# Final residual and layer norm: residual added on the TensorEngine for four row tiles, statistics and centering read from PSUM

A Trainium2 kernel in raw Bass, reviewed for correctness before it was run.

## The reference

~~~python
import jax, jax.numpy as jnp
from jax import lax
import numpy as np
D_MODEL = 1024
BATCH = 1
SEQ = 1024
DEPTH = 1
DEC_BATCH = 1
DEC_SEQ = 32
PAST_LEN = 256
CHUNK = 64
MEM_LEN = 256
HG_HEADS = 4
HG_DIM = 128
HG_WIDTH = HG_HEADS * HG_DIM
FX_HEADS = 8
FX_DIM = 64
FX_WIDTH = FX_HEADS * FX_DIM
MIX_WIDTH = HG_WIDTH + FX_WIDTH
IN_COLS = 4 * HG_WIDTH + 3 * FX_WIDTH + FX_HEADS
Q_BLOCK = 128
XA_HEADS = 4
XA_DIM = D_MODEL // XA_HEADS
N_GROUPS = 4
EXPERTS_PER_GROUP = 8
N_EXPERTS = N_GROUPS * EXPERTS_PER_GROUP
TOP_K = 2
D_EXPERT = 512
ROW_BLOCK = 128
LN_EPS = 1e-5
RMS_EPS = 1e-6
DN_ALPHA = (2 * DEPTH) ** 0.25
DN_BETA = (8 * DEPTH) ** -0.25
kernel_name = 'hymba_style_hgrn2_fox_hmoe_stream_step'
F32 = jnp.float32
def layer_norm(x, g, b):
    xf = x.astype(F32)
    xc = xf - jnp.mean(xf, axis=-1, keepdims=True)
    var = jnp.mean(xc * xc, axis=-1, keepdims=True)
    y = xc * lax.rsqrt(var + LN_EPS) * g.astype(F32) + b.astype(F32)
    return y.astype(x.dtype)
def split_projection(h):
    bounds = np.cumsum([HG_WIDTH] * 4 + [FX_WIDTH] * 3).tolist()
    return jnp.split(h, bounds, axis=-1)
def hgrn2_inputs(zq, zf, zi, lb):
    bsz, L, _ = zq.shape
    def heads(t):
        return t.astype(F32).reshape(bsz, L, HG_HEADS, HG_DIM).transpose(0, 2, 1, 3)
    zf = zf.astype(F32)
    lb = lb.astype(F32)
    logf = jnp.log(lb + (1.0 - lb) * jax.nn.sigmoid(zf))
    k = (1.0 - lb) * jax.nn.sigmoid(-zf)
    return heads(zq), heads(k), heads(zi), heads(logf)
def hgrn2_chunk(S0, q, k, v, logf):
    L = q.shape[2]
    b = jnp.cumsum(logf, axis=2)
    causal = jnp.tril(jnp.ones((L, L), dtype=bool))
    diff = b[:, :, :, None, :] - b[:, :, None, :, :]
    decay = jnp.exp(jnp.where(causal[:, :, None], diff, -jnp.inf))
    scores = jnp.einsum('bhtd,bhsd,bhtsd->bhts', q, k, decay)
    o = (jnp.einsum('bhtd,bhde->bhte', q * jnp.exp(b), S0)
         + jnp.einsum('bhts,bhse->bhte', scores, v))
    b_end = b[:, :, -1]
    S_new = (jnp.exp(b_end)[..., None] * S0
             + jnp.einsum('bhsd,bhse->bhde', k * jnp.exp(b_end[:, :, None] - b), v))
    return S_new, o
def hgrn2_prompt(q, k, v, logf):
    bsz, H, S, d = q.shape
    nc = S // CHUNK
    def chunks(t):
        return jnp.moveaxis(t.reshape(bsz, H, nc, CHUNK, t.shape[-1]), 2, 0)
    S0 = jnp.zeros((bsz, H, HG_DIM, HG_DIM), F32)
    S_fin, o = lax.scan(lambda s, c: hgrn2_chunk(s, *c), S0,
                        (chunks(q), chunks(k), chunks(v), chunks(logf)))
    return S_fin, jnp.moveaxis(o, 0, 2).reshape(bsz, H, S, d)
def hgrn2_readout(o, zg, gain):
    bsz, H, L, d = o.shape
    o = o.transpose(0, 2, 1, 3)
    o = o * lax.rsqrt(jnp.mean(o * o, axis=-1, keepdims=True) + RMS_EPS) * gain.astype(F32).reshape(H, d)
    y = o.reshape(bsz, L, H * d) * jax.nn.silu(zg.astype(F32))
    return y.astype(zg.dtype)
def fox_inputs(zq, zk, zv, zf, fbias):
    bsz, L, _ = zq.shape
    def heads(t):
        return t.reshape(bsz, L, FX_HEADS, FX_DIM)
    logf = jax.nn.log_sigmoid(zf.astype(F32) + fbias.astype(F32))
    return heads(zq), heads(zk), heads(zv), logf
def fox_attend(q, k, v, dq, dk, q_pos, k_pos):
    s = jnp.einsum('bqhd,bkhd->bhqk', q, k).astype(F32) * (FX_DIM ** -0.5)
    s = s + dq.transpose(0, 2, 1)[..., None] - dk.transpose(0, 2, 1)[:, :, None, :]
    s = jnp.where(k_pos[None, :] <= q_pos[:, None], s, -jnp.inf)
    p = jax.nn.softmax(s, axis=-1)
    return jnp.einsum('bhqk,bkhd->bqhd', p.astype(v.dtype), v)
def fox_prompt(q, k, v, logf):
    bsz, S, H, d = q.shape
    D = jnp.cumsum(logf, axis=1)
    k_pos = jnp.arange(S)
    def block(i):
        start = i * Q_BLOCK
        qb = lax.dynamic_slice_in_dim(q, start, Q_BLOCK, axis=1)
        db = lax.dynamic_slice_in_dim(D, start, Q_BLOCK, axis=1)
        return fox_attend(qb, k, v, db, D, start + jnp.arange(Q_BLOCK), k_pos)
    o = lax.map(block, jnp.arange(S // Q_BLOCK))
    return jnp.moveaxis(o, 0, 1).reshape(bsz, S, H * d)
def fox_sample(q, k, v, logf, ck, cv, clogf):
    bsz, L, H, d = q.shape
    P = ck.shape[1]
    k_all = jnp.concatenate([ck.astype(k.dtype), k], axis=1)
    v_all = jnp.concatenate([cv.astype(v.dtype), v], axis=1)
    D = jnp.cumsum(jnp.concatenate([clogf.astype(F32), logf], axis=1), axis=1)
    o = fox_attend(q, k_all, v_all, D[:, P:], D, P + jnp.arange(L), jnp.arange(P + L))
    return o.reshape(bsz, L, H * d)
def memory_kv(mem, wk, wv):
    bsz, M, _ = mem.shape
    return ((mem @ wk).reshape(bsz, M, XA_HEADS, XA_DIM),
            (mem @ wv).reshape(bsz, M, XA_HEADS, XA_DIM))
def memory_attend(x, mk, mv, wq, wo):
    bsz, L, _ = x.shape
    q = (x @ wq).reshape(bsz, L, XA_HEADS, XA_DIM)
    s = jnp.einsum('blhd,bmhd->bhlm', q, mk.astype(q.dtype)).astype(F32) * (XA_DIM ** -0.5)
    p = jax.nn.softmax(s, axis=-1)
    o = jnp.einsum('bhlm,bmhd->blhd', p.astype(x.dtype), mv.astype(x.dtype))
    return o.reshape(bsz, L, D_MODEL) @ wo
def hier_moe(x, p):
    bsz, L, D = x.shape
    T = bsz * L
    xt = x.reshape(T, D)
    rows = jnp.arange(T)
    lg = (xt @ p['w_group']).astype(F32) + p['b_group'].astype(F32)
    pg = jax.nn.softmax(lg, axis=-1)
    g_sel = jnp.argmax(lg, axis=-1).astype(jnp.int32)
    le = ((xt @ p['w_expert']).astype(F32) + p['b_expert'].astype(F32)).reshape(T, N_GROUPS, EXPERTS_PER_GROUP)
    top_v, top_i = lax.top_k(le[rows, g_sel], TOP_K)
    gate = jax.nn.softmax(top_v, axis=-1) * pg[rows, g_sel][:, None]
    eid = g_sel[:, None] * EXPERTS_PER_GROUP + top_i.astype(jnp.int32)
    A = T * TOP_K
    e_flat = eid.reshape(A)
    tok_flat = jnp.repeat(jnp.arange(T, dtype=jnp.int32), TOP_K)
    gate_flat = gate.reshape(A)
    order = jnp.argsort(e_flat)
    e_s, tok_s, gate_s = e_flat[order], tok_flat[order], gate_flat[order]
    counts = jnp.bincount(e_flat, length=N_EXPERTS)
    starts = jnp.cumsum(counts) - counts
    padded = (counts + ROW_BLOCK - 1) // ROW_BLOCK * ROW_BLOCK
    pend = jnp.cumsum(padded)
    pstart = pend - padded
    dest = pstart[e_s] + (jnp.arange(A) - starts[e_s])
    n_blocks = -(-A // ROW_BLOCK) + N_EXPERTS
    P = n_blocks * ROW_BLOCK
    tok_pad = jnp.zeros((P,), jnp.int32).at[dest].set(tok_s)
    gate_pad = jnp.zeros((P,), F32).at[dest].set(gate_s)
    blk_e = jnp.minimum(jnp.searchsorted(pend, jnp.arange(n_blocks) * ROW_BLOCK, side='right'),
                        N_EXPERTS - 1)
    xb = xt[tok_pad].reshape(n_blocks, ROW_BLOCK, D)
    w_gate, w_up, w_down = p['w_gate'], p['w_up'], p['w_down']
    def expert_block(args):
        xr, e = args
        h = jax.nn.silu(xr @ w_gate[e]) * (xr @ w_up[e])
        return h @ w_down[e]
    yb = lax.map(expert_block, (xb, blk_e)).reshape(P, D)
    y = jnp.zeros((T, D), F32).at[tok_pad].add(yb.astype(F32) * gate_pad[:, None])
    return y.astype(x.dtype).reshape(bsz, L, D)
def token_mixer_prompt(x, p):
    zq, zf, zi, zg, fq, fk, fv, ff = split_projection(x @ p['w_in'])
    hq, hk, hv, hlogf = hgrn2_inputs(zq, zf, zi, p['lb'])
    state, o = hgrn2_prompt(hq, hk, hv, hlogf)
    q, k, v, logf = fox_inputs(fq, fk, fv, ff, p['fbias'])
    y = jnp.concatenate([hgrn2_readout(o, zg, p['hg_g']), fox_prompt(q, k, v, logf)], axis=-1) @ p['w_out']
    return y, k, v, logf.astype(x.dtype), state.astype(x.dtype)
def token_mixer_sample(x, ck, cv, clogf, S0, p):
    zq, zf, zi, zg, fq, fk, fv, ff = split_projection(x @ p['w_in'])
    hq, hk, hv, hlogf = hgrn2_inputs(zq, zf, zi, p['lb'])
    state, o = hgrn2_chunk(S0.astype(F32), hq, hk, hv, hlogf)
    q, k, v, logf = fox_inputs(fq, fk, fv, ff, p['fbias'])
    y = jnp.concatenate([hgrn2_readout(o, zg, p['hg_g']),
                         fox_sample(q, k, v, logf, ck, cv, clogf)], axis=-1) @ p['w_out']
    return y, k, v, logf.astype(x.dtype), state.astype(x.dtype)
def post_mixer(x, mix, mk, mv, p):
    x = layer_norm(DN_ALPHA * x + mix, p['ln1_g'], p['ln1_b'])
    x = layer_norm(DN_ALPHA * x + memory_attend(x, mk, mv, p['xa_wq'], p['xa_wo']), p['ln2_g'], p['ln2_b'])
    return layer_norm(DN_ALPHA * x + hier_moe(x, p), p['ln3_g'], p['ln3_b'])
def setup_inputs(seed: int = 0) -> dict:
    key = jax.random.key(seed)
    ks = jax.random.split(key, 32)
    def nrm(k, shape, scale=1.0):
        return jax.random.normal(k, shape, F32) * scale
    return {
        'x_prompt': nrm(ks[0], (BATCH, SEQ, D_MODEL)),
        'x_sample': nrm(ks[1], (DEC_BATCH, DEC_SEQ, D_MODEL)),
        'cache_fox_k': nrm(ks[2], (DEPTH, DEC_BATCH, PAST_LEN, FX_HEADS, FX_DIM)),
        'cache_fox_v': nrm(ks[3], (DEPTH, DEC_BATCH, PAST_LEN, FX_HEADS, FX_DIM)),
        'cache_fox_logf': jax.nn.log_sigmoid(3.0 + nrm(ks[4], (DEPTH, DEC_BATCH, PAST_LEN, FX_HEADS))),
        'state_hgrn': nrm(ks[5], (DEPTH, DEC_BATCH, HG_HEADS, HG_DIM, HG_DIM), 0.3),
        'cache_mem_k': nrm(ks[6], (DEPTH, DEC_BATCH, MEM_LEN, XA_HEADS, XA_DIM)),
        'cache_mem_v': nrm(ks[7], (DEPTH, DEC_BATCH, MEM_LEN, XA_HEADS, XA_DIM)),
        'mem_prompt': nrm(ks[8], (BATCH, MEM_LEN, D_MODEL)),
        'w_in': nrm(ks[9], (DEPTH, D_MODEL, IN_COLS), D_MODEL ** -0.5),
        'fox_fbias': 3.0 + nrm(ks[10], (DEPTH, FX_HEADS), 0.1),
        'hgrn_lb': nrm(ks[11], (DEPTH + 1, HG_WIDTH), 0.1),
        'hgrn_norm_g': 1.0 + nrm(ks[12], (DEPTH, HG_WIDTH), 0.02),
        'w_out': nrm(ks[13], (DEPTH, MIX_WIDTH, D_MODEL), MIX_WIDTH ** -0.5 * DN_BETA),
        'ln1_g': 1.0 + nrm(ks[14], (DEPTH, D_MODEL), 0.02),
        'ln1_b': nrm(ks[15], (DEPTH, D_MODEL), 0.02),
        'xa_wq': nrm(ks[16], (DEPTH, D_MODEL, D_MODEL), D_MODEL ** -0.5),
        'xa_wk': nrm(ks[17], (DEPTH, D_MODEL, D_MODEL), D_MODEL ** -0.5),
        'xa_wv': nrm(ks[18], (DEPTH, D_MODEL, D_MODEL), D_MODEL ** -0.5),
        'xa_wo': nrm(ks[19], (DEPTH, D_MODEL, D_MODEL), D_MODEL ** -0.5 * DN_BETA),
        'ln2_g': 1.0 + nrm(ks[20], (DEPTH, D_MODEL), 0.02),
        'ln2_b': nrm(ks[21], (DEPTH, D_MODEL), 0.02),
        'moe_w_group': nrm(ks[22], (DEPTH, D_MODEL, N_GROUPS), D_MODEL ** -0.5),
        'moe_b_group': nrm(ks[23], (DEPTH, N_GROUPS), 0.01),
        'moe_w_expert': nrm(ks[24], (DEPTH, D_MODEL, N_EXPERTS), D_MODEL ** -0.5),
        'moe_b_expert': nrm(ks[25], (DEPTH, N_EXPERTS), 0.01),
        'moe_w_gate': nrm(ks[26], (DEPTH, N_EXPERTS, D_MODEL, D_EXPERT), D_MODEL ** -0.5),
        'moe_w_up': nrm(ks[27], (DEPTH, N_EXPERTS, D_MODEL, D_EXPERT), D_MODEL ** -0.5),
        'moe_w_down': nrm(ks[28], (DEPTH, N_EXPERTS, D_EXPERT, D_MODEL), D_EXPERT ** -0.5 * DN_BETA),
        'ln3_g': 1.0 + nrm(ks[29], (DEPTH, D_MODEL), 0.02),
        'ln3_b': nrm(ks[30], (DEPTH, D_MODEL), 0.02),
    }
def reference(x_prompt, x_sample, cache_fox_k, cache_fox_v, cache_fox_logf, state_hgrn,
              cache_mem_k, cache_mem_v, mem_prompt, w_in, fox_fbias, hgrn_lb, hgrn_norm_g,
              w_out, ln1_g, ln1_b, xa_wq, xa_wk, xa_wv, xa_wo, ln2_g, ln2_b, moe_w_group,
              moe_b_group, moe_w_expert, moe_b_expert, moe_w_gate, moe_w_up, moe_w_down,
              ln3_g, ln3_b):
    lb_all = jnp.cumsum(jax.nn.softmax(hgrn_lb.astype(F32), axis=0), axis=0)
    xp, xs = x_prompt, x_sample
    fkp, fvp, flp, hsp, mkp_l, mvp_l = [], [], [], [], [], []
    fks, fvs, fls, hss = [], [], [], []
    for l in range(DEPTH):
        p = {'w_in': w_in[l], 'fbias': fox_fbias[l], 'lb': lb_all[l], 'hg_g': hgrn_norm_g[l],
             'w_out': w_out[l], 'ln1_g': ln1_g[l], 'ln1_b': ln1_b[l], 'xa_wq': xa_wq[l],
             'xa_wo': xa_wo[l], 'ln2_g': ln2_g[l], 'ln2_b': ln2_b[l],
             'w_group': moe_w_group[l], 'b_group': moe_b_group[l], 'w_expert': moe_w_expert[l],
             'b_expert': moe_b_expert[l], 'w_gate': moe_w_gate[l], 'w_up': moe_w_up[l],
             'w_down': moe_w_down[l], 'ln3_g': ln3_g[l], 'ln3_b': ln3_b[l]}
        mix_p, kp, vp, lfp, sp = token_mixer_prompt(xp, p)
        mkp, mvp = memory_kv(mem_prompt, xa_wk[l], xa_wv[l])
        xp = post_mixer(xp, mix_p, mkp, mvp, p)
        mix_s, ks_, vs_, lfs, ss = token_mixer_sample(xs, cache_fox_k[l], cache_fox_v[l],
                                                      cache_fox_logf[l], state_hgrn[l], p)
        xs = post_mixer(xs, mix_s, cache_mem_k[l], cache_mem_v[l], p)
        fkp.append(kp); fvp.append(vp); flp.append(lfp); hsp.append(sp)
        mkp_l.append(mkp); mvp_l.append(mvp)
        fks.append(ks_); fvs.append(vs_); fls.append(lfs); hss.append(ss)
    return (xp, xs, jnp.stack(fkp), jnp.stack(fvp), jnp.stack(flp), jnp.stack(hsp),
            jnp.stack(mkp_l), jnp.stack(mvp_l), jnp.stack(fks), jnp.stack(fvs), jnp.stack(fls),
            jnp.stack(hss))
_drawn_inputs = setup_inputs
def setup_inputs(seed=0):
    import zlib
    import numpy as np
    out = dict(_drawn_inputs(seed))
    spreads = {}
    factors = {'cache_fox_logf': 26.277,
     'hgrn_norm_g': 12.657,
     'moe_b_group': 16.849,
     'moe_b_expert': 19.756,
     'ln3_g': 8.519,
     'ln3_b': 8.076}
    for name, (base, spread) in spreads.items():
        noise = np.random.default_rng([zlib.crc32(name.encode()), seed]).standard_normal(out[name].shape)
        drawn = base * np.exp(spread * noise) if base else spread * noise
        out[name] = __import__('jax').numpy.asarray(drawn.astype(out[name].dtype))
    for name, factor in factors.items():
        out[name] = (out[name] * factor).astype(out[name].dtype)
    return out
~~~

## The kernel before

This version passed the check below.

Parts that the change does not touch are left out, as marked.

~~~python
import numpy as np
import concourse.bass as bass
from concourse import mybir
from contextlib import ExitStack
F32 = mybir.dt.float32
I32 = mybir.dt.int32
U32 = mybir.dt.uint32
ALU = mybir.AluOpType
ACT = mybir.ActivationFunctionType
AX = mybir.AxisListType
P = 128
D = 1024
KD = D // P
SEQ, DEC = 1024, 32
T = SEQ + DEC
NT = (T + P - 1) // P
PAST, MEM = 256, 256
HH, HD = 4, 128
FH, FD = 8, 64
XH, XD = 4, 256
G, EG = 4, 8
NE = G * EG
DE = 512
KE = DE // P
C = 96
NS = C // 32
NOVER = (2 * T) // C
NB = NE + NOVER
ALPHA = 2.0 ** 0.25
LN_EPS, RMS_EPS = 1e-5, 1e-6
BANK = 512
BIG = 1.0e30
FAR = 65536.0
KX = FD + 2
ROUND = 1.5 * 2.0 ** 23
CLAMP = 80.0
THIRD = T // 3
TQ = T // 4
C_HG, C_FX = HH * HD, FH * FD
# ... lines 40 to 43 left out
def build(nc, io):
    ctx = ExitStack()
    with ctx:
        def sem(name):
            return ctx.enter_context(nc.semaphore(name))
        NCONST = 2000
        consts = ctx.enter_context(nc.sbuf_tensor("consts", [P, NCONST], F32))
# ... lines 51 to 94 left out
        ARENA = 51200
        arena = ctx.enter_context(nc.sbuf_tensor("arena", [P, ARENA], F32))
        XT, W, MIX = 0, KD * T, KD * T + 8192
        R = MIX + KD * T
        def at(a, n):
            assert a + n <= ARENA, (a, n)
            return arena[:, a:a + n]
# ... lines 102 to 117 left out
        fo = view(R + 24576, "a n", a=2, n=C_FX)
        zeros = at(R + 24576, D)
        fk = view(MIX, "t n", t=NT, n=C_FX)
        ffz = at(MIX + 4608, T)
        ffe = at(MIX + 4608 + T, T)
        fflf = at(MIX + 4608 + 2 * T, T)
        small = MIX + 4608 + 3 * T
        lfc = at(small, PAST)
        dc = at(small + PAST, PAST)
        lfc_in = view(small + 2 * PAST, "t n", t=2, n=FH)
        probs = [view(MIX, "a n", a=a, n=2 * D // a) for a in (4, 2)]
# ... lines 129 to 133 left out
        hA = [view(a, "i t", i=5, t=T) for a in (R + 8832, R + 14112)]
        tmp = at(R + 19392, T)
        scT = view(R + 20448, "a t", a=3, t=P)
        keT = view(R + 20832, "a t", a=3, t=P)
        states = view(R + 23552, "a c e", a=2, c=10, e=HD)
        Q_IN, K_IN, Q_ALL, MIDDLE, K_END = range(5)
        x1 = view(R, "t n", t=NT, n=D)
        ln_par = view(R + 9216, "i n", i=4, n=D)
        mkT = view(R + 13312, "g j m", g=2, j=8, m=MEM)
# ... lines 143 to 153 left out
        x2T = view(XT + 6144, "a b t", a=2, b=8, t=P)
        x2 = x1
        EXP = [0, 12288]
        gu = [view(a, "m k n", m=2, k=KD, n=DE) for a in EXP]
# ... lines 158 to 163 left out
        sg = view(R + 17408, "s n", s=NS, n=P)
        ln3_par = view(R + 17920, "i n", i=2, n=D)
        rt = [R + 23552]
        def route(names, **n):
# ... lines 168 to 181 left out
        gsel = route("t n", t=NT, n=G)
        big = [route("t n", t=NT, n=NE) for _ in range(4)]
        products = view(rt[0] - 3 * NT * NE, "k n", k=2 * NT, n=NE)
        chosen = route("k t n", k=2, t=NT, n=NE)
        first, second = chosen[:, 0], chosen[:, 1]
        vals = route("i t", i=18, t=NT)
        assert rt[0] <= R + 23552
        rt[0] = R + 19968
        overs = route("i e", i=4, e=NE)
        over3 = route("j e", j=NOVER, e=NE)
        gates = route("n a", n=NB, a=NS)
        tokq = route("n a", n=NB, a=NS)
        none_q = route("n a", n=NB, a=NS)
        assert rt[0] <= R + 21504
        rt[0] = R + 13312
        pick = route("k t r", k=2, t=NT, r=C)
        place = route("k t n", k=2, t=NT, n=2 * NB)
        assert rt[0] <= R + 17408
        g1 = view(0, "t n", t=NT, n=D)
        g2 = view(NT * D, "t n", t=NT, n=D)
        scrap = at(R + 9216, D)
        TAIL = [NT - 1] + list(range(NT - 1))
        psum = ctx.enter_context(nc.psum_tensor("psum", [P, 8 * BANK], F32))
        x2_dram = nc.dram_tensor("x2_rows", [T, D], F32, kind="Internal").ap()
        y_dram = nc.dram_tensor("y_blocks", [NB * C, D], F32, kind="Internal").ap()
        pe_done = sem("pe_done")
        evac = {"act": sem("act_evac"), "dve": sem("dve_evac"), "gate": sem("gate_evac")}
        x_loaded = [sem(f"x_loaded{i}") for i in range(4)]
        w_loaded = [sem(f"w_loaded{i}") for i in range(2)]
        par_loaded = sem("par_loaded")
        cache_loaded = sem("cache_loaded")
        consts_ready = sem("consts_ready")
        pool_chain, dve_chain, act_chain = sem("pool_chain"), sem("dve_chain"), sem("act_chain")
        out_done = sem("out_done")
        fk_out = sem("fk_out")
        zeros_ready, zeros_out = sem("zeros_ready"), sem("zeros_out")
        ones_rows = sem("ones_rows")
        ff_bias_added, ff_nabs, ff_exped, ff_logged = (sem(n) for n in ("ff_bias_added", "ff_nabs", "ff_exped", "ff_logged"))
        logf_ready, decay_ready, decay_placed = sem("logf_ready"), sem("decay_ready"), sem("decay_placed")
        fmax_ready, fo_ready = sem("fmax_ready"), sem("fo_ready")
        lb_exped, lb_maxed, lb_ready = sem("lb_exped"), sem("lb_maxed"), sem("lb_ready")
        f_ready, f_logged, b_ready = (sem(n) for n in ("f_ready", "f_logged", "b_ready"))
        k_ready = sem("k_ready")
# ... lines 225 to 232 left out
        sq_ready, rms_ready, hg_ready = sem("sq_ready"), sem("rms_ready"), sem("hg_ready")
        ro_ready, gated = sem("ro_ready"), sem("gated")
        res_loaded = [sem(f"res_loaded{i}") for i in range(2)]
        lnp_loaded, ln3_loaded = sem("lnp_loaded"), sem("ln3_loaded")
        pre_ln, var_ready, rstd_ready, normed, ln_ready = (sem(n) for n in ("pre_ln", "var_ready", "rstd_ready", "normed", "ln_ready"))
        mem_rows_loaded, mem_loaded, mem_out = sem("mem_rows_loaded"), sem("mem_loaded"), sem("mem_out")
        xmax_ready, xexp_ready, xp_ready = sem("xmax_ready"), sem("xexp_ready"), sem("xp_ready")
        x2_stored = sem("x2_stored")
        route_exped, route_sum, masks_ready = (sem(n) for n in ("route_exped", "route_sum", "masks_ready"))
        pick_ready, tables_ready = sem("pick_ready"), sem("tables_ready")
        places_ready, row_ready = sem("places_ready"), sem("row_ready")
        wg_in, wu_in, wd_in = ([sem(f"{n}_in{i}") for i in range(2)] for n in ("wg", "wu", "wd"))
        xe_in = [sem(f"xe_in{i}") for i in range(2)]
        y_out = [sem(f"y_out{i}") for i in range(4)]
        gu_done, y_done = sem("gu_done"), sem("y_done")
        g_exp, xt_ready, h_ready, y_ready = (sem(n) for n in ("g_exp", "xt_ready", "h_ready", "y_ready"))
        gate_ready = sem("gate_ready")
        o_w, o_down, o_x = ([sem(f"{n}{i}") for i in range(2)] for n in ("o_w", "o_down", "o_x"))
        o_xt, o_gu, o_h, o_dn, o_y = (sem(n) for n in ("o_xt", "o_gu", "o_h", "o_dn", "o_y"))
        o_gate, o_out = sem("o_gate"), sem("o_out")
        g_in = [sem(f"g_in{i}") for i in range(NT)]
        sum_ready, pair_ready = sem("sum_ready"), sem("pair_ready")
        fin_ready, mean_ready, centered = sem("fin_ready"), sem("mean_ready"), sem("centered")
        def banked(ps):
            return ps.rearrange("p (b n) -> p b n", n=BANK)[:, :, 0:THIRD]
        def thirds(x):
            return x.rearrange("p (b n) -> p b n", n=THIRD)
        jobs, bank_last, taken = {}, {}, {"act": 0, "dve": 0, "gate": 0}
        def free_banks(pe, key, banks, consumer):
            need = {}
            for b in banks:
                if b in bank_last:
                    _, _, c, n = jobs[bank_last[b]]
                    need[c] = max(need.get(c, 0), n + 1)
            for c, n in need.items():
                pe.wait_ge(evac[c], n)
            if consumer is not None:
                enter_job(key, banks, consumer)
            return psum[:, banks[0] * BANK:(banks[-1] + 1) * BANK]
        def enter_job(key, banks, consumer):
            assert key not in jobs
            jobs[key] = (len(jobs) + 1, banks, consumer, taken[consumer])
            taken[consumer] += 1
            for b in banks:
# ... lines 277 to 281 left out
        def wait_count(eng, s, n):
            if not (isinstance(n, int) and n == 0):
                eng.wait_ge(s, n)
        def emptied(eng, key):
# ... lines 286 to 308 left out
        W_ORDER = ["fk", "fq", "fv", "zi", "zf", "zq", "zg", "wo1", "wo0", "wk0", "wk1", "wv0", "wv1",
                   "wq0", "wq1", "xo1", "xo0"]
        W_LAST = {"fk": ("FK", NT - 1), "fq": ("FQ", 3), "fv": ("FV", NT - 2), "zf": ("ZF", 3, 2), "zq": ("ZQ", 3, 2),
# ... lines 312 to 316 left out
        def weights(eng, name):
            n = W_ORDER.index(name)
            eng.wait_ge(w_loaded[n % 2], 16 * (n // 2 + 1))
            return wslot[n % 2]
        assert slot_of("wo0") == 0 and slot_of("xo0") == 0
        FOX = [([0, 1, NT - 1, 2, 3], 3, [[0], [1], [2]], 2),
               ([4, 5, 6, 7], 2, [[0, 1], [2, 3]], 2)]
        FOX_FIRST = [0, 5 * FH]
        FV_LATE = [1, NT - 1, 2, 3, 4, 5, 6, 7]
        FV_STEPS = [(0, s) for s in list(range(3 * FH)) + list(range(5 * FH - 4, 5 * FH)) + [5 * FH + 1, 5 * FH + 3]] \
            + [(1, 0), (1, 1)]
        assert FV_LATE[-1] == NT - 2 and len(FV_STEPS) == 4 * len(FV_LATE)
        def key_blocks(i, h):
            if i < NT - 1:
# ... lines 331 to 335 left out
        HG = [(h, c) for h in range(HH) for c in range(NT)]
        HALVES = [(name, m, c, half) for name, m in
                  [(n, m) for m in range(HH) for n in ("ZF", "ZQ")] + [("ZG", m) for m in range(HH)]
                  for c in range(3) for half in range(2)]
        PER_HEAD = 12
        def hg_step(u):
            steps = [s for s in range(len(HG) + 2) if PER_HEAD + 5 + 4 * s // 3 == u]
            return steps[0] if steps else None
        def hg_head(u, r):
# ... lines 345 to 348 left out
        PAIR = [psum[:, 2 * i * BANK:2 * i * BANK + D] for i in range(4)]
        block = ctx.enter_context(nc.Block())
        @block.tensor
        def _(pe):
# ... lines 353 to 512 left out
            def hg_pe(s):
# ... lines 514 to 538 left out
                if 0 <= s - 2 < len(HG):
                    h, c = HG[s - 2]
                    n = rows_of(c)
                    A = hA[h % 2]
# ... lines 543 to 557 left out
            for u, (name, m, c, half) in enumerate(HALVES):
# ... lines 559 to 572 left out
                if h is not None:
                    pe.wait_ge(sq_ready, h + 1)
                    for c3 in range(3):
                        ps = free_banks(pe, ("SS", h, c3), [(ring[0] + 1 + c3) % 4], "act")
                        mm(ps[:, 0:THIRD], ones, hA[h % 2][:, K_IN, third(c3)], start=True, stop=True).then_inc(pe_done, 1)
            def turn_rows(key, banks, consumer, src, n, strided=True):
                ps = free_banks(pe, key, banks, consumer)
                for k in range(KD):
# ... lines 581 to 700 left out
            mm(ps[:, 0:(NT + 1) * NE], ones, earlier.rearrange("p t n -> p (t n)"), start=True, stop=False)
            mm(ps[:, 0:NT * NE], before, mask.rearrange("p t n -> p (t n)"), start=False, stop=True).then_inc(pe_done, 1)
            ps = free_banks(pe, ("TB",), [1], "dve")
            for k in range(2):
# ... lines 705 to 713 left out
            for a in range(NS):
                for j in range(4):
                    last = mm(ps[32 * j:32 * j + 32, a * 2 * NB:(a + 1) * 2 * NB], ident[0:C, 32 * a:32 * a + 32],
                              tables[0:C, :], start=True, stop=True)
            last.then_inc(pe_done, 1)
            emptied(pe, ("GT",))
            B_U = [psum[:, a * BANK:(a + 2) * BANK] for a in (0, 2)]
            B_Y = [psum[:, a * BANK:(a + 2) * BANK] for a in (4, 6)]
# ... lines 722 to 729 left out
            def down(b):
# ... lines 731 to 735 left out
                return last
            def step(e, b, j, first=False):
                pe.wait_ge(xt_ready, e + 1)
                pe.wait_ge(wg_in[b], 16 * j + 16)
                pe.wait_ge(wu_in[b], 16 * j + 16)
                if not first:
                    wait_count(pe, h_ready, e - 1)
                gate_up(b).then_inc(gu_done, 1)
                if not first:
                    pe.wait_ge(h_ready, e)
                    pe.wait_ge(wd_in[1 - b], 16 * (j + b))
                    if not isinstance(e, int) or e > 2:
                        pe.wait_ge(y_ready, e - 2)
                    down(1 - b).then_inc(y_done, 1)
            step(0, 0, 0, first=True)
            step(1, 1, 0)
            step(2, 0, 1)
# ... lines 753 to 762 left out
            O_Y = psum[:, 6 * BANK:8 * BANK]
            def spilled(j, b, turn_n):
# ... lines 765 to 775 left out
                pe.wait_ge(o_down[b], 16 * turn_n + 16)
                if isinstance(j, int) and j == 0:
                    pe.wait_ge(y_ready, NE)
                else:
                    pe.wait_ge(o_y, j)
                for a in range(NS):
                    pe.wait_ge(o_h, 3 * j + a + 1)
                    for k in range(KE):
                        for q in range(4):
                            last = mm(O_Y[32 * q:32 * q + 32, a * 256:(a + 1) * 256], hhT[:, b, a, k, :],
                                      wd[b][:, k, q * 256:(q + 1) * 256], start=(k == 0), stop=(k == KE - 1))
                    if a > 0:
                        last.then_inc(o_dn, 1)
            with pe.If(n_over > 0):
                spilled(0, 0, 0)
            with pe.If(n_over > 1):
                spilled(1, 1, 0)
            with pe.If(n_over > 2):
                with pe.Fori(1, NOVER // 2) as i:
                    for b in range(2):
                        with pe.If(2 * i + b < n_over):
                            spilled(2 * i + b, b, i)
            for u in range(1, NT):
                t = TAIL[u]
                pe.wait_ge(g_in[t], 32)
                if u >= 5:
                    pe.wait_ge(sum_ready, u - 3)
                for c in range(2):
                    for k, gathered in enumerate((g1, g2)):
                        last = mm(PAIR[u % 4][:, c * 512:(c + 1) * 512], ident, gathered[:, t, c * 512:(c + 1) * 512],
                                  start=(k == 0), stop=(k == 1))
                last.then_inc(pair_ready, 1)
        @block.sync
        def _(sp):
            with nc.allow_non_contiguous_dma(reason="small parameters by column"):
                sp.dma_start(x_in[:, 0, :], io["x_prompt"][0, 0:P, :]).then_inc(x_loaded[0], 16)
                sp.dma_start(wslot[0], w_p[:, :, off["fk"]:off["fk"] + 512]).then_inc(w_loaded[0], 16)
                sp.dma_start(x_in[:, 1:4, :], io["x_prompt"][0, P:4 * P, :].rearrange("(t p) n -> p t n", p=P)).then_inc(x_loaded[1], 16)
                sp.dma_start(x_in[:, 4:8, :], io["x_prompt"][0, 4 * P:8 * P, :].rearrange("(t p) n -> p t n", p=P)).then_inc(x_loaded[2], 16)
                sp.dma_start(x_in[0:DEC, 8, :], io["x_sample"][0]).then_inc(x_loaded[3], 16)
                col = lambda a: a.rearrange("(h p) -> p h", p=P)
                pars = [(w_ff, w_p[:, :, off["ff"]:off["ff"] + FH]),
                        (fbias[0:FH, :], io["fox_fbias"][0].rearrange("(p a) -> p a", a=1)),
                        (lbr[:, 0, :], col(io["hgrn_lb"][0])), (lbr[:, 1, :], col(io["hgrn_lb"][1])),
                        (gain, col(io["hgrn_norm_g"][0])),
                        (w_rt[:, :, 0:G], io["moe_w_group"][0].rearrange("(p k) n -> p k n", k=KD)),
                        (w_rt[:, :, G:G + NE], io["moe_w_expert"][0].rearrange("(p k) n -> p k n", k=KD)),
                        (b_rt[:, 0:G], io["moe_b_group"].to_broadcast([P, G])),
                        (b_rt[:, G:G + NE], io["moe_b_expert"].to_broadcast([P, NE]))]
                for dst, src in pars:
                    sp.dma_start(dst, src).then_inc(par_loaded, 16)
                sp.dma_start(kc_in, io["cache_fox_k"][0, 0].rearrange("(t p) h d -> p t (h d)", p=P)).then_inc(cache_loaded, 16)
# ... lines 828 to 992 left out
        def _(act):
            A = nc.scalar.activation
# ... lines 995 to 1122 left out
            def ln_scale(u, n):
                act.wait_ge(var_ready, u + 1)
                link(A(lnv[0:n, u % 2:u % 2 + 1], meanvar[0:n, u % 2, 1:2], ACT.Ln, bias=eps_ln[0:n, :]))
                A(rstd[0:n, u % 2:u % 2 + 1], lnv[0:n, u % 2:u % 2 + 1], ACT.Exp, scale=-0.5).then_inc(rstd_ready, 1)
            for i in range(2):
                act.wait_ge(state_out[i], 32 * HH // 2)
# ... lines 1129 to 1170 left out
            A(gl, gl, ACT.Exp).then_inc(route_exped, 1)
            A(vals[:, 4, :], vals[:, 4, :], ACT.Exp).then_inc(route_exped, 1)
            B_Y = [psum[:, a * BANK:(a + 2) * BANK] for a in (4, 6)]
            gate_rows = [psum[:, a * BANK:a * BANK + NS * 256].rearrange("p (s m n) -> p s m n", m=2, n=P)[:, :, 0, :]
# ... lines 1175 to 1188 left out
            def act_step(e, r, turn_n):
                act.wait_ge(gu_done, e + 1)
                if not isinstance(e, int) or e > 0:
                    act.wait_ge(h_ready, e)
                A(sg, gate_rows[r % 2], ACT.Exp, scale=-1.0).then_inc(g_exp, 1)
                if not isinstance(e, int) or e > 0:
                    y_rows(e - 1, (r - 1) % 2, (r - 1) % 4, turn_n)
            for e in range(7):
# ... lines 1197 to 1204 left out
            O_Y = psum[:, 6 * BANK:8 * BANK]
            def spilled(j, b):
                if isinstance(j, int) and j == 0:
                    act.wait_ge(h_ready, NE)
                else:
# ... lines 1210 to 1219 left out
                    A(ye[b][:, a, :], O_Y[:, a * 256:(a + 1) * 256], ACT.Copy, scale=gate2[:, b, a:a + 1])
                act.wait_ge(o_dn, 2 * j + 2)
                A(ye[b][:, 2, :], O_Y[:, 512:768], ACT.Copy, scale=gate2[:, b, 2:3]).then_inc(o_y, 1)
                act.wait_ge(o_y, j + 1)
                store_y(y_dram[bass.ds(j * C + NE * C, C), :], b, o_out)
                act.wait_ge(o_out, 64 * j + 64)
                A(lnv[:, 0:1], eps_ln, ACT.Copy)
            with act.If(n_over > 0):
                spilled(0, 0)
            with act.If(n_over > 1):
                spilled(1, 1)
            with act.If(n_over > 2):
                with act.Fori(1, NOVER // 2) as i:
                    for b in range(2):
                        with act.If(2 * i + b < n_over):
                            spilled(2 * i + b, b)
            for i in range(4):
                act.wait_ge(y_out[i], 64 * NE // 4)
            A(rstd[:, 1:2], eps_ln, ACT.Copy).then_inc(fin_ready, 1)
            for u, t in enumerate(TAIL):
                n = rows_of(t)
                y = x1[0:n, t, :]
                total, neg_mean, squares, log_var, scale = (vals[0:n, i, t:t + 1] for i in range(5))
                act.wait_ge(sum_ready, u + 1)
                link(A(scrap[0:n, :], y, ACT.Copy, accum_out=total))
                A(neg_mean, total, ACT.Copy, scale=-1.0 / D).then_inc(mean_ready, 1)
                act.wait_ge(mean_ready, u + 1)
                link(A(scrap[0:n, :], y, ACT.Square, bias=neg_mean, accum_out=squares))
                link(A(log_var, squares, ACT.Ln, bias=eps_ln[0:n, :], scale=1.0 / D))
                A(scale, log_var, ACT.Exp, scale=-0.5).then_inc(rstd_ready, 1)
        @block.vector
        def _(dve):
            V = nc.vector
            link = chain_of(dve, dve_chain)
            TS, TT, STT = V.tensor_scalar, V.tensor_tensor, V.scalar_tensor_tensor
            def copy_job(key, out, src):
                take(V.tensor_copy(out, src), key)
            def copy_rows(key, out, n):
                ps = filled(dve, key)
                if n == DEC:
                    for j in range(4):
                        last = V.tensor_copy(out[:, j * P:(j + 1) * P], ps[DEC * j:DEC * j + DEC, 0:P])
                    take(last, key)
                else:
                    copy_job(key, out, ps[0:n, :])
# ... lines 1265 to 1279 left out
            for j in range(4):
                last = TS(ffz[0:FH, j * TQ:(j + 1) * TQ], ps[32 * j:32 * j + FH, 0:TQ], fbias[0:FH, :], None, ALU.add)
            take(last, ("FF",))
            dve.wait_ge(evac["dve"], jobs[("FF",)][3] + 1)
            STT(ffe[0:FH, :], ffz[0:FH, :], -1.0, ffz[0:FH, :], ALU.mult, ALU.min).then_inc(ff_nabs, 1)
            dve.wait_ge(ff_logged, 1)
            STT(fflf[0:FH, :], ffz[0:FH, :], 0.0, ffe[0:FH, :], ALU.min, ALU.subtract).then_inc(logf_ready, 1)
            dve.wait_ge(logf_ready, 1)
            dve.wait_ge(cache_loaded, 16 * 3)
# ... lines 1289 to 1296 left out
            link(running(ffz[0:FH, SEQ:T], fflf[0:FH, SEQ:T], dc[0:FH, PAST - 1:PAST]))
            link(TS(dc[0:FH, :], dc[0:FH, :], -1.0, None, ALU.mult))
            TS(ffe[0:FH, :], ffz[0:FH, :], -1.0, None, ALU.mult).then_inc(decay_ready, 1)
            copy_job(("FV", 0), fv[:, 0, :], filled(dve, ("FV", 0)))
            lf_ps = filled(dve, ("LF",))
# ... lines 1302 to 1304 left out
            for p, (tiles, nbuf, _, lag) in enumerate(FOX):
                steps = [(i, h) for i in tiles for h in range(FH)]
                for s in range(len(steps) + lag + 3):
                    if s < len(steps):
                        i, h = steps[s]
                        ps = filled(dve, ("S", p, s))
                        nq, n = rows_of(i), score_cols(i)
                        link(TT(ps[0:nq, n - nq:n], ps[0:nq, n - nq:n], causal_add[0:nq, 0:nq], ALU.add))
                        V.tensor_reduce(nmax[0:nq, s % 4:s % 4 + 1], ps[0:nq, 0:n], AX.X, ALU.max, negate=True)\
                            .then_inc(fmax_ready, 1)
                    if (p, s) in FV_STEPS and FV_STEPS.index((p, s)) % 4 == 3:
                        t = FV_LATE[FV_STEPS.index((p, s)) // 4]
                        n = rows_of(t)
                        copy_rows(("FV", t), fv[0:n, t, :], n)
                    u = s - lag
                    if 0 <= u < len(steps):
                        i, h = steps[u]
                        blocks = key_blocks(i, h)
                        nb, nq = min(4, len(blocks)), rows_of(i)
                        ps = filled(dve, ("PT", p, u, 0)).rearrange("p (b t) -> p b t", t=P)
                        if i < NT - 1:
# ... lines 1326 to 1357 left out
            def keys_and_sums(h):
                k = hk[:, h % 2, :]
                dve.wait_ge(f_logged, h + 1)
                TS(k, k, -1.0, 1.0, ALU.mult, ALU.add).then_inc(k_ready, 1)
                for c in range(NT):
                    b = hb[:, h % 2, cols_of(c)]
# ... lines 1364 to 1374 left out
            def clamp_arg(h):
                dve.wait_ge(arg_in_taken, h + 1)
                a = hA[h % 2][:, Q_IN, :]
                TS(a, a, CLAMP, -CLAMP, ALU.min, ALU.max).then_inc(arg_in_ready, 1)
            def query(h, piece):
                H = hA[h % 2]
# ... lines 1381 to 1405 left out
            def hg_dve(s):
# ... lines 1407 to 1415 left out
                if 0 <= s - 1 < len(HG):
                    h, c = HG[s - 1]
                    ps = filled(dve, ("DS", s - 1))
                    S = states[:, h % 2]
# ... lines 1420 to 1466 left out
            def norm(u, t, g, b):
# ... lines 1468 to 1472 left out
                dve.wait_ge(var_ready, u + 1)
                STT(y, y, meanvar[0:n, u % 2, 0:1], g[0:n, :], ALU.subtract, ALU.mult).then_inc(normed, 1)
                dve.wait_ge(normed, u + 1)
                dve.wait_ge(rstd_ready, u + 1)
                STT(y, y, rstd[0:n, u % 2:u % 2 + 1], b[0:n, :], ALU.mult, ALU.add).then_inc(ln_ready, 1)
            dve.wait_ge(lnp_loaded, 64)
            for t in range(NT):
# ... lines 1480 to 1534 left out
            for s in range(NT + 4):
                if s < NT:
                    n = rows_of(s)
                    ps = filled(dve, ("XS", s)).rearrange("p (h m) -> p h m", m=MEM)
                    link(V.tensor_reduce(xmx[0:n, s % 2, :], ps[0:n, :, :], AX.X, ALU.max, negate=True))
                    TS(xmx[0:n, s % 2, :], xmx[0:n, s % 2, :], XD ** -0.5, None, ALU.mult).then_inc(xmax_ready, 1)
                    emptied(dve, ("XS", s))
                    link(V.reciprocal(xrv[0:n, s % 2, :], xsm[0:n, s % 2, :]))
# ... lines 1543 to 1573 left out
            RR, OO, EE, TA, TB_ = (vals[:, i:i + 2, :].rearrange("p k t -> p (k t)") for i in (5, 7, 9, 13, 15))
# ... lines 1575 to 1621 left out
            link(V.tensor_reduce(over_f[:, 0:NOVER], over3, AX.X, ALU.add))
            link(TS(over_f[:, 0:NOVER], over_f[:, 0:NOVER], float(NE - 1), None, ALU.min))
            link(V.tensor_copy(over_f[:, NOVER:NOVER + 1], oend[:, NE - 1:NE]))
            link(V.tensor_copy(over_i, over_f))
# ... lines 1626 to 1629 left out
            both = ps[:, 0:NS * 2 * NB].rearrange("p (a m n) -> p m n a", m=2, n=NB)
            link(TS(none_q, both[:, 0], 0.0, FAR, ALU.is_equal, ALU.mult))
            link(TS(none_q, none_q, quarter, -4.0, ALU.add, ALU.add))
            link(STT(tokq, both[:, 0], 4.0, none_q, ALU.mult, ALU.add))
            V.tensor_copy(tok_idx, tokq).then_inc(tables_ready, 1)
            take(V.tensor_copy(gates, both[:, 1]), ("GT",))
            emptied(dve, ("GT",))
            halves_of = [psum[:, a * BANK:a * BANK + NS * 256].rearrange("p (s m n) -> p s m n", m=2, n=P) for a in (0, 2)]
            def silu_up(b, n):
                TS(sg, sg, 1.0, None, ALU.add).then_inc(silu_step, 1)
                dve.wait_ge(silu_step, n + 1)
                V.reciprocal(sg, sg).then_inc(silu_step, 1)
# ... lines 1642 to 1650 left out
            def x_turned(e, b, j):
                dve.wait_ge(xe_in[b], 16 * NS * j + 16 * NS)
                if not isinstance(e, int) or e > 1:
                    dve.wait_ge(gu_done, e - 1)
                turn_x(b).then_inc(xt_ready, 1)
            def dve_expert(e, b, j, last_one=False):
                if not last_one:
                    x_turned(e + 1, 1 - b, j + b)
                dve.wait_ge(g_exp, e + 1)
                silu_up(b, 4 * e)
                if not isinstance(e, int) or e > 1:
                    dve.wait_ge(y_done, e - 1)
                turn_h(b).then_inc(h_ready, 1)
                if not isinstance(e, int) or e > 1:
                    dve.wait_ge(y_ready, e - 1)
                V.tensor_copy(gate2[:, b:b + 1, :], gates[:, bass.ds(e, 1), :]).then_inc(gate_ready, 1)
# ... lines 1667 to 1670 left out
            with dve.Fori(1, NE // 2 - 1) as i:
                dve_expert(2 * i + 1, 1, i)
                dve_expert(2 * i + 2, 0, i + 1)
            dve_expert(NE - 1, 1, NE // 2 - 1, last_one=True)
            n_over = dve.value_load(over_i[0:1, NOVER:NOVER + 1], min_val=0, max_val=NOVER)
            def spilled(j, b, turn_n):
# ... lines 1677 to 1685 left out
                for a in range(NS):
                    n, s_a = 12 * j + 4 * NE + 4 * a, sg[:, a, :]
                    gate, up = (psum[:, (3 * b + a) * BANK + m * P:(3 * b + a) * BANK + m * P + P] for m in range(2))
                    dve.wait_ge(g_exp, 3 * j + NE + a + 1)
                    TS(s_a, s_a, 1.0, None, ALU.add).then_inc(silu_step, 1)
                    dve.wait_ge(silu_step, n + 1)
                    V.reciprocal(s_a, s_a).then_inc(silu_step, 1)
                    dve.wait_ge(silu_step, n + 2)
                    TT(s_a, s_a, gate, ALU.mult).then_inc(silu_step, 1)
                    dve.wait_ge(silu_step, n + 3)
                    TT(hh[:, a, :], s_a, up, ALU.mult).then_inc(silu_step, 1)
                    dve.wait_ge(silu_step, n + 4)
                    V.transpose(hhT[:, b, a], hh[:, a, :].rearrange("p (d k) -> p k d", k=KE)).then_inc(o_h, 1)
            with dve.If(n_over > 0):
                spilled(0, 0, 0)
            with dve.If(n_over > 1):
                spilled(1, 1, 0)
            with dve.If(n_over > 2):
                with dve.Fori(1, NOVER // 2) as i:
                    for b in range(2):
                        with dve.If(2 * i + b < n_over):
                            spilled(2 * i + b, b, i)
            dve.wait_ge(ln3_loaded, 32)
            for u in range(NT + 2):
                if u < NT:
                    t = TAIL[u]
                    n = rows_of(t)
                    y = x1[0:n, t, :]
                    if u == 0:
                        dve.wait_ge(g_in[t], 32)
                        link(TT(g1[0:n, t, :], g1[0:n, t, :], g2[0:n, t, :], ALU.add))
                        pair = g1[0:n, t, :]
                    else:
                        dve.wait_ge(pair_ready, u)
                        pair = PAIR[u % 4][0:n, :]
                    STT(y, y, ALPHA, pair, ALU.mult, ALU.add).then_inc(sum_ready, 1)
                if 1 <= u <= NT:
                    t = TAIL[u - 1]
                    n = rows_of(t)
                    dve.wait_ge(mean_ready, u)
                    STT(g1[0:n, t, :], x1[0:n, t, :], vals[0:n, 1, t:t + 1], ln3_par[0:n, 0, :], ALU.add, ALU.mult)\
                        .then_inc(centered, 1)
                if u >= 2:
                    t = TAIL[u - 2]
                    n = rows_of(t)
                    dve.wait_ge(centered, u - 1)
                    dve.wait_ge(rstd_ready, 2 * NT + u - 1)
                    STT(x1[0:n, t, :], g1[0:n, t, :], vals[0:n, 4, t:t + 1], ln3_par[0:n, 1, :], ALU.mult, ALU.add)\
                        .then_inc(ln_ready, 1)
        @block.gpsimd
        def _(pool):
            Q = nc.gpsimd
            link = chain_of(pool, pool_chain)
            Q.memset(zeros, 0.0).then_inc(zeros_ready, 1)
            link(Q.memset(ones, 1.0))
            link(Q.memset(ident, 0.0))
            link(Q.memset(causal_add, 0.0))
            link(Q.memset(keep_le, 1.0))
            Q.memset(one_col, 1.0)
            Q.memset(eps_ln, LN_EPS)
            link(Q.memset(quarter, 3.0))
            for j in range(3):
                link(Q.memset(quarter[32 * j:32 * j + 32, :], float(j)))
            link(Q.affine_select(out=ident, in_=ident, compare_op=ALU.not_equal, fill=1.0, base=0,
                                 pattern=[[-1, P]], channel_multiplier=1))
            Q.memset(eps_rms, RMS_EPS).then_inc(consts_ready, 1)
# ... lines 1752 to 1780 left out
            def keys(h):
                H = hA[h % 2]
# ... lines 1783 to 1794 left out
            pool.wait_ge(pe_done, jobs[("MT", 1)][0])
            Q.iota(e_iota, [[1, NE]], base=0, channel_multiplier=0, allow_small_or_imprecise_dtypes=True)
            Q.iota(e_rev, [[-1, NE]], base=NE, channel_multiplier=0, allow_small_or_imprecise_dtypes=True)
            Q.iota(tokf, [[P, NT]], base=1, channel_multiplier=1, allow_small_or_imprecise_dtypes=True)
            Q.iota(blk_iota, [[1, NB]], base=0, channel_multiplier=0, allow_small_or_imprecise_dtypes=True)
            Q.iota(row_iota, [[1, C]], base=0, channel_multiplier=0, allow_small_or_imprecise_dtypes=True)
            Q.memset(logits, 0.0).then_inc(consts_ready, 1)
            pool.wait_ge(masks_ready, 1)
            link(Q.memset(pick[:, 0, NT - 1, :], 0.0))
            pool.wait_ge(places_ready, 1)
            for t in range(NT):
                n = rows_of(t)
                Q.tensor_scalar(pick[0:n, 0, t, :], row_iota[0:n, :], vals[0:n, 5, t:t + 1], None, ALU.is_equal)\
                    .then_inc(row_ready, 1)
            pool.wait_ge(x2_stored, 16 * NT)
# ... lines 1810 to 1817 left out
            for e in range(NE):
                if e == 2:
                    for i, n in enumerate(("ln3_g", "ln3_b")):
                        pool.dma_start(ln3_par[:, i, :], io[n].to_broadcast([P, D])).then_inc(ln3_loaded, 16)
                if e >= 2:
                    pool.wait_ge(xt_ready, e - 1)
                gather(e, e % 2, xe_in[e % 2])
            n_over = pool.value_load(over_i[0:1, NOVER:NOVER + 1], min_val=0, max_val=NOVER)
            for j in range(NOVER):
                with pool.If(n_over > j):
# ... lines 1828 to 1831 left out
                    gather(NE + j, j % 2, o_x[j % 2])
            pool.wait_ge(fin_ready, 1)
            for t in TAIL:
                n = rows_of(t)
# ... lines 1836 to 1839 left out
_INS = ["x_prompt", "x_sample", "cache_fox_k", "cache_fox_v", "cache_fox_logf", "state_hgrn", "cache_mem_k",
# ... lines 1841 to 1843 left out
_OUTS = [("y_p", (SEQ, D)), ("y_s", (DEC, D)), ("fox_k_p", (SEQ, C_FX)), ("fox_v_p", (SEQ, C_FX)),
         ("logf_p", (SEQ, FH)), ("state_p", (HH, HD, HD)), ("mem_k", (MEM, D)), ("mem_v", (MEM, D)),
         ("fox_k_s", (DEC, C_FX)), ("fox_v_s", (DEC, C_FX)), ("logf_s", (DEC, FH)), ("state_s", (HH, HD, HD))]
_SHAPES = [(1, SEQ, D), (1, DEC, D), (1, 1, SEQ, FH, FD), (1, 1, SEQ, FH, FD), (1, 1, SEQ, FH), (1, 1, HH, HD, HD),
           (1, 1, MEM, XH, XD), (1, 1, MEM, XH, XD), (1, 1, DEC, FH, FD), (1, 1, DEC, FH, FD), (1, 1, DEC, FH),
           (1, 1, HH, HD, HD)]
def kernel(**inputs):
# ... lines 1851 to 1854 left out
    for name in _INS:
        a = np.ascontiguousarray(inputs[name])
        arrays[f"in_{name}"] = a
        io[name] = nc.dram_tensor(f"in_{name}", a.shape, mybir.dt.from_np(a.dtype), kind="ExternalInput").ap()
    for name, shape in _OUTS:
        io[name] = nc.dram_tensor(f"out_{name}", shape, F32, kind="ExternalOutput").ap()
# ... lines 1861 to 1864 left out
~~~

## The change

The last stage adds the two gathered expert outputs to the scaled residual and normalises. For the four tail positions in `WITH_RESIDUAL`, the TensorEngine now accumulates `ALPHA * x1` through a scaled identity while the gathers are still in flight, then adds `g1` and `g2` to the same banks. The Scalar engine takes its sums, and the Vector engine its centered rows, directly from PSUM. This removes four full-width Vector additions from the tail.

~~~diff
--- before.py
+++ after.py
@@ -199,8 +199,10 @@
         assert rt[0] <= R + 17408
         g1 = view(0, "t n", t=NT, n=D)
         g2 = view(NT * D, "t n", t=NT, n=D)
         scrap = at(R + 9216, D)
+        ident_alpha = at(24576, P)
+        WITH_RESIDUAL = range(1, 5)
         TAIL = [NT - 1] + list(range(NT - 1))
         psum = ctx.enter_context(nc.psum_tensor("psum", [P, 8 * BANK], F32))
         x2_dram = nc.dram_tensor("x2_rows", [T, D], F32, kind="Internal").ap()
         y_dram = nc.dram_tensor("y_blocks", [NB * C, D], F32, kind="Internal").ap()
@@ -250,9 +252,9 @@
         o_w, o_down, o_x = ([sem(f"{n}{i}") for i in range(2)] for n in ("o_w", "o_down", "o_x"))
         o_xt, o_gu, o_h, o_dn, o_y = (sem(n) for n in ("o_xt", "o_gu", "o_h", "o_dn", "o_y"))
         o_gate, o_out = sem("o_gate"), sem("o_out")
         g_in = [sem(f"g_in{i}") for i in range(NT)]
-        sum_ready, pair_ready = sem("sum_ready"), sem("pair_ready")
+        sum_ready, pair_ready, alpha_ready = sem("sum_ready"), sem("pair_ready"), sem("alpha_ready")
         fin_ready, mean_ready, centered = sem("fin_ready"), sem("mean_ready"), sem("centered")
         def banked(ps):
             return ps.rearrange("p (b n) -> p b n", n=BANK)[:, :, 0:THIRD]
         def thirds(x):
@@ -794,17 +796,23 @@
                 with pe.Fori(1, NOVER // 2) as i:
                     for b in range(2):
                         with pe.If(2 * i + b < n_over):
                             spilled(2 * i + b, b, i)
+            pe.wait_ge(fin_ready, 1)
+            pe.wait_ge(alpha_ready, 1)
+            for u in WITH_RESIDUAL:
+                for c in range(0, D, 512):
+                    mm(PAIR[u % 4][:, c:c + 512], ident_alpha, x1[:, TAIL[u], c:c + 512], start=True, stop=False)
             for u in range(1, NT):
                 t = TAIL[u]
                 pe.wait_ge(g_in[t], 32)
                 if u >= 5:
-                    pe.wait_ge(sum_ready, u - 3)
+                    pe.wait_ge(centered, u - 3)
+                    pe.wait_ge(rstd_ready, 2 * NT + u - 3)
                 for c in range(2):
                     for k, gathered in enumerate((g1, g2)):
                         last = mm(PAIR[u % 4][:, c * 512:(c + 1) * 512], ident, gathered[:, t, c * 512:(c + 1) * 512],
-                                  start=(k == 0), stop=(k == 1))
+                                  start=(k == 0 and u not in WITH_RESIDUAL), stop=(k == 1))
                 last.then_inc(pair_ready, 1)
         @block.sync
         def _(sp):
             with nc.allow_non_contiguous_dma(reason="small parameters by column"):
@@ -1237,11 +1245,14 @@
                 act.wait_ge(y_out[i], 64 * NE // 4)
             A(rstd[:, 1:2], eps_ln, ACT.Copy).then_inc(fin_ready, 1)
             for u, t in enumerate(TAIL):
                 n = rows_of(t)
-                y = x1[0:n, t, :]
+                y = x1[0:n, t, :] if u not in WITH_RESIDUAL else PAIR[u % 4][0:n, :]
                 total, neg_mean, squares, log_var, scale = (vals[0:n, i, t:t + 1] for i in range(5))
-                act.wait_ge(sum_ready, u + 1)
+                if u in WITH_RESIDUAL:
+                    act.wait_ge(pair_ready, u)
+                else:
+                    act.wait_ge(sum_ready, 1 if u == 0 else u + 1 - len(WITH_RESIDUAL))
                 link(A(scrap[0:n, :], y, ACT.Copy, accum_out=total))
                 A(neg_mean, total, ACT.Copy, scale=-1.0 / D).then_inc(mean_ready, 1)
                 act.wait_ge(mean_ready, u + 1)
                 link(A(scrap[0:n, :], y, ACT.Square, bias=neg_mean, accum_out=squares))
@@ -1704,11 +1715,12 @@
                 with dve.Fori(1, NOVER // 2) as i:
                     for b in range(2):
                         with dve.If(2 * i + b < n_over):
                             spilled(2 * i + b, b, i)
+            TS(ident_alpha, ident, ALPHA, None, ALU.mult).then_inc(alpha_ready, 1)
             dve.wait_ge(ln3_loaded, 32)
             for u in range(NT + 2):
-                if u < NT:
+                if u < NT and u not in WITH_RESIDUAL:
                     t = TAIL[u]
                     n = rows_of(t)
                     y = x1[0:n, t, :]
                     if u == 0:
@@ -1722,9 +1734,10 @@
                 if 1 <= u <= NT:
                     t = TAIL[u - 1]
                     n = rows_of(t)
                     dve.wait_ge(mean_ready, u)
-                    STT(g1[0:n, t, :], x1[0:n, t, :], vals[0:n, 1, t:t + 1], ln3_par[0:n, 0, :], ALU.add, ALU.mult)\
+                    y = x1[0:n, t, :] if u - 1 not in WITH_RESIDUAL else PAIR[(u - 1) % 4][0:n, :]
+                    STT(g1[0:n, t, :], y, vals[0:n, 1, t:t + 1], ln3_par[0:n, 0, :], ALU.add, ALU.mult)\
                         .then_inc(centered, 1)
                 if u >= 2:
                     t = TAIL[u - 2]
                     n = rows_of(t)
~~~

## The check

The check is the build for the chip, then a run in the instruction-level simulator with its race detector on. The run must end, and the outputs must be finite and agree with the reference within bounds. The ways it can end:

A. it passes
B. a data race: two accesses to the same memory (SBUF, PSUM or DRAM) that nothing orders, a PSUM bank conflict among them
C. a semaphore race: a wait that different increments can meet, or an increment or clear that is not ordered with a wait and can change what the wait sees
D. deadlock or hang: instructions wait on each other for ever, whether the build finds the cycle, the simulator stops, or the run times out
E. NaN or inf turns up in an output or on the way
F. wrong values: finite, but they differ from the reference by more than the check allows
G. a read of memory that was never written or still holds another tile's data, or an access out of bounds
H. the build refuses the kernel: no space, an operand or instruction that the hardware rules do not allow, or a check of the builder such as low-precision accumulation
I. the chip stops the program with an error

## The review, before the run

**PSUM `PAIR`, readers against each other (least trusted).** For u = 1..4 both ACT and DVE now read `PAIR[u % 4]`.
- ACT runs its `Copy` with `accum_out=total`, raises `mean_ready` to u+1, waits `act.wait_ge(mean_ready, u + 1)`, then issues `Square` over the same 1024 columns.
- DVE, in iteration u+1, executes `dve.wait_ge(mean_ready, u)` with its own u, which is the same value. It then issues `STT(g1[...], y, ...)` with `y = PAIR[(u - 1) % 4]`.
- Example, tail position 1: `mean_ready` = 2 releases ACT `Square` on banks 2 and 3 and DVE `STT` on banks 2 and 3, all 128 partitions. Nothing orders them. DVE does not wait for `rstd_ready` before centering, and ACT does not wait for `centered`.

Before the change both reads hit `x1` in SBUF, where two readers are harmless. The Trainium skill's "PSUM — Partial Sum Buffer" page says any two engines on one bank and quadrant collide, ACT and DVE reads included. So this pair is a bank conflict even though neither access writes. The open question is whether the race detector counts read against read.

**PSUM `PAIR`, PE writes against readers.**
- First use: `pe.wait_ge(fin_ready, 1)` follows ACT's last expert read and the `y_out` waits. `alpha_ready` follows DVE's last gate/up read. Together they free all eight banks.
- Reuse at u = 5: it needs both readers of position 1 finished. `centered >= 2` is DVE's second centering, and `rstd_ready >= 2*NT + 2` is ACT's second tail scale. u = 8 needs 5 and 2*NT+5, the readers of position 4. These are correct.

**Accumulation.** Each half of a pair is one 512-column bank. The residual matmul opens it with `start=True`. The gathered matmuls use `start=False` when u is in `WITH_RESIDUAL`, and k = 1 closes it. The four open groups sit in disjoint bank pairs: 2-3, 4-5, 6-7 and 0-1. No group clears another's bits.

**Semaphore counts.**
- `sum_ready` now rises for u = 0 and 5..8, five times. ACT waits 1, then u+1-4 = 2..5. This matches.
- `pair_ready` still rises eight times. ACT waits for u at positions 1..4, and DVE waits for u at 5..8.
- `mean_ready`, `centered` and the tail's share of `rstd_ready` still rise once per tile.
- `alpha_ready` has one increment and one wait.

**Deadlock.** PE at u = 5 needs DVE iteration 2 and ACT position 1, which need only `pair_ready` 1. DVE skips the sum step in iterations 1..4, so it does not block before those centerings. Neither `fin_ready` nor `alpha_ready` depends on tail PE work. No cycle found.

**`ident_alpha` at 24576..24704.** `EXP[1]` holds 8192 words of gate/up from 12288; with 4096 words of `wd`, it ends at 24576. `R` = 25088. `g2` ends at 18432, so the gathers do not touch it. Earlier `MIX` users are far behind. The omitted expert views could sit in this gap, but the write comes after all spilled work on DVE. The tile is fully written and `alpha_ready` orders the PE read.

**`x1` and `g1`.** The PE reads `x1` tiles 0..3, all with 128 rows. DVE overwrites them only after `pair_ready`, then `mean_ready`, then `centered`. `g1` is overwritten by centering only after the PE read it, through the same chain.

**Operand rules.** The DVE instruction has one PSUM tensor input, with `ln3_par` in SBUF. ACT reads two contiguous fp32 banks. The PE writes 512 fp32 columns per matmul.

**Numerics.** `ALPHA` times the identity, accumulated in fp32, gives the same sum in another order. Mean, squares and scale follow the old formulas.

Everything closes except the ACT `Square` beside the DVE centering on one bank.

A 0.40, B 0.50, C 0.01, D 0.02, E 0.01, F 0.02, G 0.01, H 0.02, I 0.01

Forecast: B

## The result

The version failed with a data race.

~~~text
PsumBankConflict: PSUM bank conflict (core 0): Activation READ(psum) and the earlier DVE READ(psum) both use PSUM bank 2, partitions 0-31, and nothing orders them: the earlier instruction is DVE instruction #1157 and engine Activation is only synchronized with DVE instructions through #1155. Two engines may not access one 2048-byte PSUM bank within the same 32-partition quadrant at the same time, reads included and whether or not their bytes overlap (here partitions 0-127 on DVE and 0-127 on Activation): the bank is one single-ported RAM per partition and the hardware does not arbitrate. On trn2 the NEFF runs to completion and NRT reports TRAINIUM_NC_ERROR_TYPE_PSUM_COLLISION (NRT_EXEC_COMPLETED_WITH_ERR, code 1004), a colliding read can return corrupted data and a colliding Activation or DVE write is mostly dropped; measured for every pairing of a PE write, an Activation read or write and a DVE read or write in one block, clean across quadrants and across banks. Order the two with a semaphore wait, or put them on different banks. (neuron-cc's scheduler fences such pairs, in a pass concourse does not run; Tile serializes the accesses to each PSUM bank.)
Prior Instruction I-9913 : DVE TensorScalarPtr wait:S[mean_ready]>=2 out=[dt.float32@arena_set:[[51200, 128], [1, 1024]]] in=[dt.float32@psum_set+1024:[[4096, 128], [1, 1024]], dt.float32@arena_set+48401:[[51200, 128], [1, 1]], dt.float32@arena_set+43008:[[51200, 128], [1, 1024]]] op0=AluOpType.add reverse0=False op1=AluOpType.mult reverse1=False apply_transpose=False is_tensor_scalar_addr=False is_scalar_tensor_tensor=True is_tensor_tensor_scan=False negate_second_output=False  update:S[centered]++1
Current Instruction I-7634 : ACT Activation wait:S[mean_ready]>=2 out=[dt.float32@arena_set+34304:[[51200, 128], [1, 1024]], dt.float32@arena_set+48410:[[51200, 128], [1, 1]]] in=[dt.float32@psum_set+1024:[[4096, 128], [1, 1024]], dt.float32@arena_set+48401:[[51200, 128], [1, 1]], 1, 0] func=ActivationFunctionType.Square  update:S[act_chain]++1
~~~

## The repair

A later version passed the same check. Against the failing version:

~~~diff
--- before.py
+++ after.py
@@ -1729,19 +1729,22 @@
                         pair = g1[0:n, t, :]
                     else:
                         dve.wait_ge(pair_ready, u)
                         pair = PAIR[u % 4][0:n, :]
                     STT(y, y, ALPHA, pair, ALU.mult, ALU.add).then_inc(sum_ready, 1)
                 if 1 <= u <= NT:
                     t = TAIL[u - 1]
                     n = rows_of(t)
                     dve.wait_ge(mean_ready, u)
-                    y = x1[0:n, t, :] if u - 1 not in WITH_RESIDUAL else PAIR[(u - 1) % 4][0:n, :]
+                    y = x1[0:n, t, :]
+                    if u - 1 in WITH_RESIDUAL:
+                        dve.wait_ge(rstd_ready, 2 * NT + u)
+                        y = PAIR[(u - 1) % 4][0:n, :]
                     STT(g1[0:n, t, :], y, vals[0:n, 1, t:t + 1], ln3_par[0:n, 0, :], ALU.add, ALU.mult)\
                         .then_inc(centered, 1)
                 if u >= 2:
                     t = TAIL[u - 2]
                     n = rows_of(t)
                     dve.wait_ge(centered, u - 1)
                     dve.wait_ge(rstd_ready, 2 * NT + u - 1)
                     STT(x1[0:n, t, :], g1[0:n, t, :], vals[0:n, 4, t:t + 1], ln3_par[0:n, 1, :], ALU.mult, ALU.add)\
                         .then_inc(ln_ready, 1)
~~~

## Why

**The lines.** Two edits move the readers of one value from SBUF to PSUM. On ACT, `y = x1[0:n, t, :] if u not in WITH_RESIDUAL else PAIR[u % 4][0:n, :]` feeds both the `Copy` and the `Square`. On DVE, `y = x1[0:n, t, :] if u - 1 not in WITH_RESIDUAL else PAIR[(u - 1) % 4][0:n, :]` feeds the centering `STT`. ACT's first wait changed from `sum_ready` to `pair_ready`; the `mean_ready` waits in front of the `Square` and the centering stayed as they were when both engines read `x1`.

**The order of events, tail position 1.**
- `PAIR[1]` starts at word 1024 of each PSUM partition. At 512 words per bank, that is banks 2 and 3.
- ACT waits `pair_ready` 1, reads the pair with `Copy`, and writes `neg_mean`, which raises `mean_ready` to 2. It then waits `mean_ready` 2 and issues `Square`.
- DVE reaches the centering of position 1 in its trip u = 2, with `dve.wait_ge(mean_ready, 2)`.
- The same increment releases both. Both read 128 partitions of banks 2 and 3, and no later wait lies in front of either.

The message matches. Both instructions wait `S[mean_ready]>=2` and both read `psum_set+1024`. One is the ACT `Square` into word 34304, which is `scrap` at R + 9216. The other is the DVE instruction that raises `centered`. Positions 2 to 4 have the same shape on their own pairs; the message names position 1 alone.

**Waits that looked close but do not help.**
- `pe.wait_ge(centered, u - 3)` and `pe.wait_ge(rstd_ready, 2 * NT + u - 3)` make the PE wait for both readers before it reuses a pair. They do not order the readers against each other.
- `dve.wait_ge(rstd_ready, 2 * NT + u - 1)` in trip 2 stands after the centering, and covers position 0 only.

Before the change, the centering and the `Square` were unordered in the same way, but on `x1` in SBUF, and that version passed.

**The repair.** The line that removes the fault is `dve.wait_ge(rstd_ready, 2 * NT + u)`, under `if u - 1 in WITH_RESIDUAL:`. The tail adds one `rstd_ready` per position after 2·NT = 18 earlier ones. Trip u = 2 therefore waits for 20, the `Exp` of position 1. That `Exp` follows `Ln`, which follows the linked `Square`, so the `Square` has finished its read. The earlier `Copy` was already ordered through `mean_ready`.

This is a cure: it adds a real order between the two readers of each pair. It closes no cycle. At positions 1 to 4 the one wait of ACT on another engine is `pair_ready` 1 to 4, and the PE needs `centered` only from u = 5 on.

The split of `y` into a default and an override only makes room for the conditional wait. Positions 0 and 5 to 8 still centre from `x1` and need no such wait.

**Not settled.** The passing run shows that the rest of the change, with `ident_alpha` at 24576 and the open accumulation groups, meets the check. No timing is shown, so it is open whether the tail still gains: DVE now waits for ACT's `Square`, `Ln` and `Exp` before centering four of the nine tiles.

## On a chip

It can do harm on trn2 when the two reads are in one bank at the same time. The Trainium skill's "PSUM — Partial Sum Buffer" page reports that overlapping ScalarE and VectorE reads of one bank and quadrant raise `PSUM_COLLISION` (status 1004), and that colliding reads mostly return wrong data. No run of this kernel on a chip is shown.

## The review in hindsight

The review was right, in letter and in cause. The deciding step was to follow one increment to both of its waiters: "`mean_ready` = 2 releases ACT `Square` on banks 2 and 3 and DVE `STT` on banks 2 and 3, all 128 partitions." It then checked that neither side waits for the other through `rstd_ready` or `centered`. The tool names the same pair, the same wait and the same bank.

It left open "whether the race detector counts read against read" and gave A 0.40 for it. The result answers that: reads are included.

One supporting line was firmer than its ground. The clause "with 4096 words of `wd`, it ends at 24576" gives `wd` a place that no printed line states; the 12288-word spacing of `EXP` fits it but does not show it. The review did add that omitted expert views could lie there. The later passing version keeps `ident_alpha` at that address, so nothing came of it.

## What to carry to other kernels

When a change moves an operand from SBUF to PSUM, list every engine that reads or writes anything in its banks and look for a wait between the accesses of each two engines. Two engines that read one SBUF operand are no data race; in one PSUM bank and quadrant they need an order, even when neither writes. One semaphore that releases two engines can start them together, and a wait that holds the next writer until both have finished says nothing about the two readers.
